# A change to a kernel

A Trainium2 kernel in Tile for eight cores. Each change is traced through the code before it is run; then its result is given, and at the end why.

## The inputs

From the reference program:

~~~python
D_MODEL = 2048
BATCH = 1
SEQ = 256
DEPTH = 2
BLOCK_Q = 128
RMS_EPS = 1e-6
ROPE_THETA = 10000.0
MASK_VALUE = -1e30
DA_HEADS = 8
DA_QK_DIM = 128
DA_V_DIM = 2 * DA_QK_DIM
DA_WIDTH = DA_HEADS * DA_V_DIM
LAMBDA_STD = 0.1
SB_HEADS = 16
SB_HEAD_DIM = 128
SB_WIDTH = SB_HEADS * SB_HEAD_DIM
SEGMENT_SIZES = (
    2 * DA_HEADS * DA_QK_DIM,
    2 * DA_HEADS * DA_QK_DIM,
    DA_WIDTH,
    DA_WIDTH,
    SB_WIDTH,
    SB_WIDTH,
    SB_WIDTH,
    SB_WIDTH,
    D_MODEL,
    D_MODEL,
)
IN_COLS = sum(SEGMENT_SIZES)
kernel_name = "hybrid_diffattn_stickbreaking_gated"
_drawn_inputs = setup_float32
def setup_float32(seed: int = 0) -> dict:
    key = jax.random.key(0)
    ks = jax.random.split(key, 13)
    f32 = jnp.float32
    x = jax.random.normal(ks[0], (BATCH, SEQ, D_MODEL), f32)
    norm_gain = 1.0 + 0.02 * jax.random.normal(ks[1], (DEPTH, D_MODEL), f32)
    w_in = jax.random.normal(ks[2], (DEPTH, D_MODEL, IN_COLS), f32) * D_MODEL ** -0.5
    qk_q_gain = 1.0 + 0.02 * jax.random.normal(ks[3], (DEPTH, DA_QK_DIM), f32)
    qk_k_gain = 1.0 + 0.02 * jax.random.normal(ks[4], (DEPTH, DA_QK_DIM), f32)
    lambda_q1 = LAMBDA_STD * jax.random.normal(ks[5], (DEPTH, DA_QK_DIM), f32)
    lambda_k1 = LAMBDA_STD * jax.random.normal(ks[6], (DEPTH, DA_QK_DIM), f32)
    lambda_q2 = LAMBDA_STD * jax.random.normal(ks[7], (DEPTH, DA_QK_DIM), f32)
    lambda_k2 = LAMBDA_STD * jax.random.normal(ks[8], (DEPTH, DA_QK_DIM), f32)
    subln_gain = 1.0 + 0.02 * jax.random.normal(ks[9], (DEPTH, DA_V_DIM), f32)
    w_branch_a = jax.random.normal(ks[10], (DEPTH, DA_WIDTH, D_MODEL), f32) * DA_WIDTH ** -0.5
    w_branch_b = jax.random.normal(ks[11], (DEPTH, SB_WIDTH, D_MODEL), f32) * SB_WIDTH ** -0.5
    w_out = jax.random.normal(ks[12], (DEPTH, D_MODEL, D_MODEL), f32) * D_MODEL ** -0.5
    return {"x": x, "norm_gain": norm_gain, "w_in": w_in,
            "qk_q_gain": qk_q_gain, "qk_k_gain": qk_k_gain,
            "lambda_q1": lambda_q1, "lambda_k1": lambda_k1,
            "lambda_q2": lambda_q2, "lambda_k2": lambda_k2,
            "subln_gain": subln_gain, "w_branch_a": w_branch_a,
            "w_branch_b": w_branch_b, "w_out": w_out}
def setup_float32(seed=0):
    import zlib
    import numpy as np
    out = dict(_drawn_inputs(seed))
    spreads = {}
    factors = {'norm_gain': 3.514,
     'qk_q_gain': 8.0,
     'qk_k_gain': 8.0,
     'lambda_k2': 7.793,
     'subln_gain': 8.0}
    for name, (base, spread) in spreads.items():
        noise = np.random.default_rng([zlib.crc32(name.encode()), seed]).standard_normal(out[name].shape)
        drawn = base * np.exp(spread * noise) if base else spread * noise
        out[name] = __import__('jax').numpy.asarray(drawn.astype(out[name].dtype))
    for name, factor in factors.items():
        out[name] = (out[name] * factor).astype(out[name].dtype)
    return out
def setup_inputs():
    return {k: jnp.asarray(v).astype(jnp.bfloat16) for k, v in setup_float32(0).items()}
~~~

## The kernel

This version passes the check below. Parts that the changes do not touch are left out, as marked.

~~~python
import math
import ml_dtypes
import numpy as np
import concourse.bass as bass
from concourse import mybir
F32 = mybir.dt.float32
F32R = mybir.dt.float32r
F16 = mybir.dt.float16
BF = mybir.dt.bfloat16
I32 = mybir.dt.int32
AF = mybir.ActivationFunctionType
OP = mybir.AluOpType
# ... lines 13 to 21 left out
NEG = -1e30
# ... lines 23 to 26 left out
        "w_branch_a": (None, None, c),
        "w_branch_b": (None, None, c),
        "w_out": (None, None, c),
    }
def _tables():
# ... lines 32 to 40 stand in the diff
    causal = np.where(i[None, :] <= i[:, None], 0.0, NEG).astype(np.float32)
# ... lines 42 to 50 stand in the diff
    f32c, bfc = _consts()
    const_np = nc.inline_tensor(f32c, name="const_mats")
    const_bf = nc.inline_tensor(bfc, name="const_bf")
    nc.scalar.preload_act_table_set("natural_log_exp_and_others")
    from contextlib import ExitStack
    with ExitStack() as st:
        one = st.enter_context(tc.tile_pool(name="one", bufs=1))
        wp = st.enter_context(tc.tile_pool(name="wp", bufs=16))
        tp2 = st.enter_context(tc.tile_pool(name="tp2", bufs=6))
        w32p = st.enter_context(tc.tile_pool(name="w32p", bufs=4))
        wk = st.enter_context(tc.tile_pool(name="wk", bufs=1))
        wk2 = st.enter_context(tc.tile_pool(name="wk2", bufs=2))
        sm = st.enter_context(tc.tile_pool(name="sm", bufs=4))
        ps = st.enter_context(tc.tile_pool(name="ps", bufs=1, space=bass.MemoryType.PSUM))
        def ptile(tag, shape=(128, 512), dt=F32, bufs=2):
            return ps.tile(list(shape), dt, tag=tag, name=tag, bufs=bufs)
        hg16 = [one.tile([128, 8, 256], F16, name=f"hg16_{b}") for b in range(2)]
        hg32 = [one.tile([128, 8, 257], F32R, name=f"hg32_{b}") for b in range(2)]
        gua = [one.tile([128, 8, 256], F16, name=f"gua{b}") for b in range(2)]
        gub = [one.tile([128, 8, 256], F16, name=f"gub{b}") for b in range(2)]
        gy = [one.tile([128, 8, 256], F16, name=f"gy{b}") for b in range(2)]
        gx = [t[:].bitcast(BF) for t in gua]
        G = [list(range(8))]
        NS = 4 * 3 + 4 + 2 + 2
        shared = [t[:] for grp in (hg16, hg32, gua, gub, gy) for t in grp]
        cc = st.enter_context(tc.collective(replica_groups=G, shared_outs=shared, sems=NS))
        st.enter_context(tc.manual_schedule(engines={PE, SP, POOL}))
        sems = list(cc.sems)
        def bcast(dst, src):
            s = sems.pop(0)
# ... lines 81 to 106 stand in the diff
            )
            nc.sync.dma_start(grow2[2:6, :], ins["subln_gain"].rearrange("l (j p) -> (l j) p", p=128))
            for i, name in enumerate(("lambda_q1", "lambda_q2", "lambda_k1", "lambda_k2")):
                nc.sync.dma_start(grow2[6 + 2 * i : 8 + 2 * i, :], ins[name][:, :])
            nc.sync.dma_start(
                xo_in[:], ins["x"][0][:, bass.ds(pid * 256, 256)].rearrange("(b p) n -> p b n", p=128)
            )
        def seg_load(l, a, b2, nm, gate):
            tiles = []
            for i in range(4):
                t = wp.tile([128, 4, 512], BF, tag="w", name=f"w{nm}{l}_{i}")
# ... lines 118 to 129 left out
        W = [{}, {}]
        def load(l, nm, gate=False):
            if nm in SEG:
                W[l][nm] = seg_load(l, *SEG[nm], nm, gate)
                return
            W[l][nm] = []
            if nm == "ab":
                for i in range(4):
                    t = wp.tile([128, 2, 4, 256], BF, tag="w", name=f"wab{l}_{i}")
                    for j, n2 in enumerate(("w_branch_b", "w_branch_a")):
                        nc.sync.dma_start(
                            t[:, j], ins[n2][l][i * 512 : (i + 1) * 512, :].rearrange("(k p) n -> p k n", p=128)
                        )
                    W[l][nm].append(t)
            else:
                for i in range(2):
                    t = wp.tile([128, 8, 256], BF, tag="w", name=f"wo{l}_{i}")
                    for j in range(2):
                        nc.sync.dma_start(
                            t[:, j * 4 : (j + 1) * 4],
                            ins["w_out"][l][i * 1024 + j * 512 : i * 1024 + (j + 1) * 512, :].rearrange(
                                "(k p) n -> p k n", p=128
                            ),
                        )
                    W[l][nm].append(t)
        def convert0():
            W[0]["qk32"] = []
            for i in range(4):
                t = w32p.tile([128, 4, 512], F32R, tag="w32", name=f"w32_0_{i}")
                w = W[0]["qk"][i]
# ... lines 160 to 183 stand in the diff
        gown = g2T[:, 0:2]
        growf = one.tile([32, 128], F32, name="growf")
        grow2f = one.tile([14, 128], F32, name="grow2f")
        epst = one.tile([128, 1], F32, name="epst")
        nc.vector.memset(epst[:], EPS)
        xoT = [one.tile([128, 256], F32, name=f"xoT{b}") for b in range(2)]
        NR = {}
        rstd, rp, eprp, ss, diag = {}, {}, {}, {}, {}
        def prep(b):
            ss[b] = sm.tile([128, 2], F32, tag="ss0", name="ss0")
            junk = tp2.tile([128, 256], BF, tag="t2k", name="junk")
            nc.scalar.activation(junk[:, 0:256], xt[b][:, 0:256], AF.Square, accum_out=ss[b][:, 0:1])
            v = sm.tile([128, 1], F32, tag="v0", name="v0")
            nc.vector.tensor_scalar(v[:], ss[b][:, 0:1], 1.0 / 256, EPS, OP.mult, OP.add)
            nc.scalar.activation(v[:], v[:], AF.Ln)
            rs = sm.tile([128, 1], F32, tag="rs0", name="rs0")
            nc.scalar.activation(rs[:], v[:], AF.Exp, scale=-0.5)
            r = one.tile([128, 1], F32, name=f"rp{b}")
# ... lines 202 to 212 stand in the diff
            for i in idx:
                tp = ptile("tr")
                for k in range(4):
                    kk = i * 4 + k
                    nc.tensor.matmul(
# ... lines 218 to 231 stand in the diff
            nc.scalar.activation(junkl[:, 0:1792], xt[b][:, 256:2048], AF.Square, accum_out=ss[b][:, 1:2])
            e = one.tile([128, 1], F32, name=f"eprp{b}")
            nc.vector.tensor_scalar(e[:], r[:], r[:], EPS, OP.mult, OP.mult)
            eprp[b] = e
            sv = sm.tile([128, 1], F32, tag="sv", name="sv")
            nc.vector.tensor_tensor(sv[:], ss[b][:, 0:1], ss[b][:, 1:2], OP.add)
            nc.vector.tensor_scalar(sv[:], sv[:], r[:], r[:], OP.mult, OP.mult)
            nc.vector.tensor_scalar(sv[:], sv[:], 1.0 / 2048, e[:], OP.mult, OP.add)
            nc.scalar.activation(sv[:], sv[:], AF.Ln)
            rd = one.tile([128, 1], F32, name=f"rstd0_{b}")
            nc.scalar.activation(rd[:], sv[:], AF.Exp, scale=-0.5)
            rstd[0, b] = rd
        def rows(l, b):
# ... lines 245 to 267 stand in the diff
                li = 0.8 - 0.6 * math.exp(-0.3 * l)
                nlam[l] = one.tile([128, 1], F32, name=f"nlam{l}")
                nc.vector.tensor_tensor(nlam[l][:], le[:, 2 + l : 3 + l], le[:, l : l + 1], OP.subtract)
                nc.vector.tensor_scalar(nlam[l][:], nlam[l][:], li, None, OP.subtract)
                nsg[l] = one.tile([128, 2], F32, name=f"nsg{l}")
                nc.vector.tensor_scalar(nsg[l][:], g2T[:, 2 + 2 * l : 4 + 2 * l], li - 1.0, None, OP.mult)
        def own_x():
            for b in range(2):
                tp = ptile("tr")
                for j in range(2):
                    nc.tensor.matmul(
                        tp[:, j * 128 : (j + 1) * 128], xo_in[:, b, j * 128 : (j + 1) * 128], idb, start=True, stop=True
                    )
                nc.vector.tensor_copy(xoT[b][:], tp[:, 0:256])
        CT, ST, nsg, nlam = {}, {}, {}, {}
        def tables(l):
# ... lines 284 to 305 stand in the diff
                        start=(k == 0 and g == 0), stop=(k == 15 and g == 3), skip_group_check=True,
                    )
            return p
        KT, SKT, V = {}, {}, {}
        for l in range(2):
            KT[l] = wk.tile([128, 2, 256], F32, tag="KT", name="KT")
            SKT[l] = wk.tile([128, 2, 256], F16, tag="SKT", name="SKT")
            V[l] = wk.tile([128, 2, 512], F16, tag="V", name="V")
        class Blk:
# ... lines 315 to 321 stand in the diff
                for i in range(4):
                    for t in blks:
# ... lines 324 to 329 stand in the diff
            def R(s):
                l, b = s.l, s.b
                sred = sm.tile([128, 1], F32, tag="sred", name="sred")
                nc.vector.tensor_reduce(
                    sred[:], hg32[b][:, :, 256:257].bitcast(F32).rearrange("p r o -> p (r o)"), AX.X, OP.add
                )
                nc.vector.tensor_scalar(sred[:], sred[:], -1.0 / 2048, eprp[b][:], OP.mult, OP.add)
                nc.scalar.activation(sred[:], sred[:], AF.Ln)
                rd = one.tile([128, 1], F32, name=f"rstd1_{b}")
                nc.scalar.activation(rd[:], sred[:], AF.Exp, scale=-0.5)
                rstd[l, b] = rd
                rows(l, b)
            def QP(s):
# ... lines 343 to 357 left out
                qn = tp2.tile([128, 4, 128], F32, tag="t2k", name="qn")
# ... lines 359 to 362 left out
                ta = tp2.tile([128, 4, 128], F32, tag="t2k", name="ta")
                tb = tp2.tile([128, 4, 128], F32, tag="t2k", name="tb")
                def v4(t):
                    return t[:].rearrange("p (i m) d -> p i m d", i=2)
                ct, sn = CT[l, b], ST[l, b]
                nc.vector.tensor_tensor(
                    v4(ta), v4(qn), ct[:].unsqueeze(2).to_broadcast([128, 2, 2, 128]), OP.mult
                )
                for lo, ro in ((0, 64), (64, 0)):
                    nc.vector.tensor_tensor(
                        v4(tb)[:, :, :, lo : lo + 64], v4(qn)[:, :, :, ro : ro + 64],
                        sn[:, :, lo : lo + 64].unsqueeze(2).to_broadcast([128, 2, 2, 64]), OP.mult,
                    )
                nc.vector.tensor_tensor(ta[:], ta[:], tb[:], OP.add)
                s.qr = ta
# ... lines 378 to 384 stand in the diff
            def DS(s):
                l, b, N, kT = s.l, s.b, s.nk * 128, KT[s.l]
                sc = ptile("sc")
                scv = sc[:, 0 : 2 * N].rearrange("p (m k) -> p m k", m=2)
                for m in range(2):
                    nc.tensor.matmul(scv[:, m, :], s.qT[:, m, :], kT[:, m, 0:N], start=(m == 0), stop=False,
                                     skip_group_check=True)
                    nc.tensor.matmul(scv[:, m, b * 128 : N], idb, mcaus, start=False, stop=(m == 1),
                                     skip_group_check=True)
                mx = sm.tile([128, 2], F32, tag="mx", name="mx")
                nc.vector.tensor_reduce(mx[:], scv, AX.X, OP.max, negate=True)
                pr = tp2.tile([128, 2, 256], F32, tag="t2k", name="pr")
# ... lines 397 to 401 left out
                rc = sm.tile([128, 2], F32, tag="rc", name="rc")
                nc.vector.reciprocal(rc[:], s2[:])
                nc.vector.tensor_scalar(pr[:, 1, 0:N], pr[:, 1, 0:N], rc[:, 1:2], nlam[l][:], OP.mult, OP.mult)
                s.a16 = wk2.tile([128, 256], F16, tag="a16", name="a16")
                nc.vector.scalar_tensor_tensor(
                    s.a16[:, 0:N], pr[:, 0, 0:N], rc[:, 0:1], pr[:, 1, 0:N], OP.mult, OP.add
                )
            def AT(s):
                N = s.nk * 128
                tp = ptile("tr", (128, 512), F16)
                for kt in range(s.nk):
# ... lines 413 to 420 stand in the diff
                s.sqT = wk2.tile([128, 2, 128], F16, tag="sqT", name="sqT")
                nc.vector.scalar_tensor_tensor(
                    s.sqT[:], p[:, 0:256].rearrange("p (m t) -> p m t", m=2), -SCALE, nr, OP.mult, OP.mult
                )
                nc.vector.scalar_tensor_tensor(
                    SKT[s.l][:, :, s.tok], p[:, 256:512].rearrange("p (m t) -> p m t", m=2), -1.0, nr, OP.mult, OP.mult
                )
            def SS(s):
                b, nk, N, skT = s.b, s.nk, s.nk * 128, SKT[s.l]
                s.sc = sc = ptile("sc")
                scv = sc[:, 0 : 2 * N].rearrange("p (h k q) -> p h k q", h=2, k=nk)
                for h in range(2):
                    for kt in range(nk):
                        diag = kt == b
                        nc.tensor.matmul(
                            scv[:, h, kt], skT[:, h, kt * 128 : (kt + 1) * 128], s.sqT[:, h, :],
                            start=(h == 0 and kt == 0), stop=False, skip_group_check=True,
                        )
                        if diag:
                            nc.tensor.matmul(scv[:, h, kt], idb, mstrict, start=False, stop=(h == 1),
                                             skip_group_check=True)
                zc = tp2.tile([128, 512], F32, tag="t2k", name="zc")
# ... lines 443 to 466 stand in the diff
            def OUT(s):
                nk, vv = s.nk, V[s.l]
                wv = s.wT[:, 0 : 2 * nk * 128].rearrange("p (h k q) -> p h k q", h=2, k=nk)
                s.ov = ov = ptile("ov", bufs=1)
                for h in range(2):
                    for kt in range(nk):
                        nc.tensor.matmul(
                            ov[:, 256 + h * 128 : 384 + h * 128], vv[:, kt, 256 + h * 128 : 384 + h * 128],
                            wv[:, h, kt], start=(kt == 0), stop=(kt == nk - 1),
                        )
                for j in range(2):
                    for kt in range(nk):
                        nc.tensor.matmul(
                            ov[:, j * 128 : (j + 1) * 128], vv[:, kt, j * 128 : (j + 1) * 128],
                            s.aT[:, kt * 128 : (kt + 1) * 128], start=(kt == 0), stop=(kt == nk - 1),
                        )
                s.oj = wk.tile([128, 256], F32R, tag="oj", name="oj")
                nc.scalar.activation(s.oj[:], ov[:, 0:256], AF.Square)
            def RO(s):
                tp = ptile("tr")
                for j in range(2):
                    nc.tensor.matmul(tp[:, 0:128], mean256[:], s.oj[:, j * 128 : (j + 1) * 128], start=(j == 0),
                                     stop=(j == 1))
                ro = wk.tile([128, 128], F32, tag="ro", name="ro")
                nc.scalar.activation(ro[:], tp[:, 0:128], AF.Ln, bias=epst[:])
                nc.scalar.activation(ro[:], ro[:], AF.Exp, scale=-0.5)
                s.on = wk.tile([128, 2, 128], F32, tag="on", name="on")
                nc.vector.tensor_tensor(
                    s.on[:], s.ov[:, 0:256].rearrange("p (j t) -> p j t", j=2),
                    ro[:].unsqueeze(1).to_broadcast([128, 2, 128]), OP.mult,
                )
            def sig(s, p, out):
                z = tp2.tile([128, 512], F32, tag="t2k", name="z")
                nc.vector.tensor_tensor(
                    z[:].rearrange("p (g t) -> p g t", g=4), p[:].rearrange("p (g t) -> p g t", g=4),
                    NR[s.l, s.b][:, 0:1, :].to_broadcast([128, 4, 128]), OP.mult,
                )
                nc.vector.tensor_scalar(out[:], z[:], 40.0, None, OP.min)
                nc.scalar.activation(out[:], out[:], AF.Exp)
# ... lines 506 to 513 stand in the diff
                nc.vector.scalar_tensor_tensor(
                    s.sz[:, 256:512], z[:, 256:512], -1.0, nz[:, 256:512], OP.mult, OP.mult
                )
                for j in range(2):
                    nc.vector.scalar_tensor_tensor(
                        s.sz[:, j * 128 : (j + 1) * 128], z[:, j * 128 : (j + 1) * 128], nsg[s.l][:, j : j + 1],
# ... lines 520 to 534 stand in the diff
                b, wt = s.b, W[s.l]["ab"]
                p = ptile("pj", bufs=3)
                for i, src in enumerate((gub, gua)):
                    if i == 1 and mid:
                        mid()
                    for k in range(16):
                        for j in range(2):
                            nc.tensor.matmul(
                                p[:, i * 256 + j * 128 : i * 256 + (j + 1) * 128],
                                wt[k // 4][:, i, k % 4, j * 128 : (j + 1) * 128], chunk(src[b], k),
                                start=(i == 0 and k == 0 and j == 0), stop=(i == 1 and k == 15 and j == 1),
                                skip_group_check=True,
                            )
                yt = tp2.tile([128, 512], F32, tag="t2k", name="yt")
# ... lines 549 to 552 left out
            def Bh(s, j):
                b, wt = s.b, W[s.l]["ab"]
                p = ptile("pj", bufs=3)
# ... lines 556 to 561 left out
                yt = tp2.tile([128, 2, 128], F32, tag="t2k", name="yt")
# ... lines 563 to 569 left out
            def O(s):
                b, wt = s.b, W[s.l]["o"]
                p = ptile("pj", bufs=3)
                for k in range(16):
                    for j in range(2):
                        nc.tensor.matmul(
                            p[:, j * 128 : (j + 1) * 128], wt[k // 8][:, k % 8, j * 128 : (j + 1) * 128],
                            chunk(gy[b], k), start=(k == 0 and j == 0), stop=(k == 15 and j == 1),
                            skip_group_check=True,
                        )
                nc.vector.tensor_tensor(xoT[b][:], p[:, 0:256], xoT[b][:], OP.add)
                xs = wk.tile([128, 2, 128], F32, tag="xs", name="xs")
                nc.vector.scalar_tensor_tensor(
                    xs[:], xoT[b][:].rearrange("p (j t) -> p j t", j=2), -1.0,
                    NR[0, b][:, 1:2, :].to_broadcast([128, 2, 128]), OP.mult, OP.mult,
                )
                pay = wk.tile([128, 256], F16, tag="payx", name="payx")
# ... lines 587 to 598 stand in the diff
                    nc.tensor.matmul(tp[:, 0:1], s.xq[:, j], nones[:, 0:1], start=(j == 0), stop=(j == 1))
                nc.vector.tensor_copy(s.pay32[:, 256:257].bitcast(F32), tp[:, 0:1])
                bcast(hg32[s.b][:], s.pay32[:])
            def F(s, halves):
                b, wt = s.b, W[s.l]["o"]
                n = 256 // halves
                ps_ = [ptile("pj", bufs=3) for _ in range(halves)]
# ... lines 606 to 612 stand in the diff
                for hf, p in enumerate(ps_):
                    for k in order:
                        nc.tensor.matmul(
                            p[:, 0:n], chunk(gy[b], k), wt[k // 8][:, k % 8, hf * n : (hf + 1) * n],
                            start=False, stop=(k == 15), skip_group_check=True,
                        )
                    xf = wk2.tile([128, 256], BF, tag="xf", name="xf")
                    nc.vector.tensor_copy(xf[:, 0:n], p[:, 0:n])
                    bcast(gx[b][:, :, hf * n : (hf + 1) * n], xf[:, 0:n])
                nc.sync.dma_start(
                    outs[0][0, b * 128 : (b + 1) * 128, :].rearrange("p (r f) -> p r f", r=8), gx[b]
                )
# ... lines 625 to 709 stand in the diff
        c0.F(1)
        c1.F(2)
~~~

## The check

Each version is built for the chip and then run in the instruction-level simulator with its race detector on. The run must end, and the outputs must be finite and agree with the reference within bounds. A version can fail by a data race, a semaphore race, a deadlock, NaN or inf, wrong values, a read of memory that it has not written, or a refusal by the build. The simulator fills memory that was never written with NaN and refuses most reads of bytes that still belong to an earlier tile. Tile gives a tile its slot at its first write; tiles of one tag take their slots in the order in which the code first writes them, while other ready work may be reordered; a deadlock over slots is found when the kernel is built.

## Change 1, to the kernel above

~~~diff
--- before.py
+++ after.py
@@ -32,9 +32,8 @@
     d = 128
     inv = np.exp(-(np.arange(0, d, 2, dtype=np.float32) / d) * np.float32(math.log(10000.0))).astype(np.float32)
     ang = np.arange(256, dtype=np.float32)[:, None] * inv[None, :]
-    cos, sin = np.cos(ang).astype(np.float32), np.sin(ang).astype(np.float32)
-    t = np.stack([np.concatenate([cos, cos], 1), np.concatenate([-sin, sin], 1)], 1)
-    return np.ascontiguousarray(t.reshape(2, 128, 2, 128).transpose(1, 0, 2, 3)).astype(np.float32)
+    t = np.stack([np.cos(ang), np.sin(ang)], 1).astype(np.float32)
+    return np.ascontiguousarray(t.reshape(2, 128, 2, 64).transpose(1, 0, 2, 3)).astype(np.float32)
 def _consts():
     i = np.arange(128)
     ident = np.eye(128, dtype=np.float32)
@@ -42,9 +41,8 @@
     strict_t = np.where(i[:, None] < i[None, :], 0.0, NEG).astype(np.float32)
     tri = np.where(i[:, None] >= i[None, :], -1.0, 0.0).astype(np.float32)
     ones = -np.ones((128, 128), np.float32)
-    f32 = np.ascontiguousarray(np.stack([ident, tri, ones], 1))
-    bf = np.ascontiguousarray(np.stack([ident, causal, strict_t], 1)).astype(ml_dtypes.bfloat16)
-    return f32, bf
+    bf = np.ascontiguousarray(np.stack([ident, causal, strict_t, tri, ones], 1)).astype(ml_dtypes.bfloat16)
+    return ident, bf
 def kernel(tc, ins, outs):
     nc = tc.nc
     cos_sin = nc.inline_tensor(_tables(), name="rope_tables")
@@ -81,26 +79,29 @@
             inc = cc.remote_dma_broadcast_einops(dst, src, remote_sem=s, repeat="R p f -> S p R f")
             cc.wait_inc(s, inc, acquire=[dst])
         xt = [wp.tile([128, 2048], BF, tag="w", name=f"xt{b}") for b in range(2)]
-        cm = one.tile([128, 3, 128], F32, name="cm")
-        bmat = one.tile([128, 3, 128], BF, name="bmat")
+        ident = one.tile([128, 128], F32, name="ident")
+        bmat = one.tile([128, 5, 128], BF, name="bmat")
+        nones = one.tile([128, 128], F32, name="nones")
+        warm = wk.tile([128, 512], BF, tag="sz", name="warm")
+        nc.vector.memset(warm[:], 0.0)
+        nc.vector.memset(nones[:], -1.0)
         grow = one.tile([32, 128], BF, name="grow")
         grow2 = one.tile([14, 128], BF, name="grow2")
-        cs = one.tile([128, 2, 2, 128], F32, name="cs")
+        cs = one.tile([128, 2, 2, 64], F32, name="cs")
         xo_in = one.tile([128, 2, 256], BF, name="xo_in")
         gains = one.tile([128, 2, 256], BF, name="gains")
         nc.scalar.dma_start(grow[:], ins["norm_gain"].rearrange("l (k p) -> (l k) p", p=128))
-        nc.scalar.dma_start(cm[:, 0, :], const_np[:, 0, :])
-        for b in range(2):
-            for lo, hi in ((0, 256), (256, 1024), (1024, 2048)):
-                nc.sync.dma_start(xt[b][:, lo:hi], ins["x"][0, b * 128 : (b + 1) * 128, lo:hi])
+        nc.scalar.dma_start(ident[:], const_np[:, :])
+        for b, lo, hi in ((0, 0, 256), (0, 256, 1024), (1, 0, 256), (0, 1024, 2048), (1, 256, 2048)):
+            nc.sync.dma_start(xt[b][:, lo:hi], ins["x"][0, b * 128 : (b + 1) * 128, lo:hi])
         pid = nc.sync.partition_id()
-        def load_late():
+        def load_gains():
             for i, name in enumerate(("qk_q_gain", "qk_k_gain")):
                 nc.sync.dma_start(
                     gains[:, i, :], ins[name].rearrange("l c -> (l c)").unsqueeze(0).to_broadcast([128, 256])
                 )
             nc.sync.dma_start(cs[:], cos_sin[:, :, :, :])
-            nc.sync.dma_start(cm[:, 1:3, :], const_np[:, 1:3, :])
+        def load_late():
             nc.sync.dma_start(bmat[:], const_bf[:, :, :])
             nc.sync.dma_start(
                 grow2[0:2, :], ins["norm_gain"][1, bass.ds(pid * 256, 256)].rearrange("(j p) -> j p", p=128)
@@ -160,24 +161,25 @@
                 nc.vector.tensor_copy(t[:, 0, :], w[:, 0, :])
                 nc.gpsimd.tensor_copy(t[:, 3, :], w[:, 3, :])
                 for k in (1, 2):
-                    nc.scalar.copy(t[:, k, :], w[:, k, :])
+                    a = nc.scalar.copy(t[:, k, :], w[:, k, :])
+                with tc.issue_after(a.ins):
+                    prep16(0, i)
                 W[0]["qk32"].append(t)
-        def convert1(*idx):
-            gate = sm.tile([128, 1], F32, tag="gate", name="gate")
-            nc.gpsimd.memset(gate[:], 1.0)
-            for i in idx:
+            return a
+        def convert1(after_act, after_dve):
+            W[1]["qk32"] = []
+            for i in range(4):
                 t = w32p.tile([128, 4, 512], F32R, tag="w32", name=f"w32_1_{i}")
                 w = W[1]["qk"][i]
-                for k in range(4):
-                    if k % 2:
-                        nc.scalar.activation(t[:, k, :], w[:, k, :], AF.Copy, scale=gate[:])
-                    else:
-                        nc.vector.tensor_scalar(t[:, k, :], w[:, k, :], gate[:], None, OP.mult)
-                W[1].setdefault("qk32", []).append(t)
-        ident = cm[:, 0, :]
+                with tc.issue_after(after_act.ins), tc.issue_after(after_dve.ins):
+                    for k in range(4):
+                        if k % 2:
+                            nc.scalar.copy(t[:, k, :], w[:, k, :])
+                        else:
+                            nc.vector.tensor_copy(t[:, k, :], w[:, k, :])
+                W[1]["qk32"].append(t)
         id16 = one.tile([128, 128], F16, name="id16")
-        idb, mcaus, mstrict = bmat[:, 0, :], bmat[:, 1, :], bmat[:, 2, :]
-        tri, nones = cm[:, 1, :], cm[:, 2, :]
+        idb, mcaus, mstrict, tri, nonesb = (bmat[:, i, :] for i in range(5))
         mean256 = one.tile([128, 128], F32R, name="mean256")
         gT = one.tile([128, 16], F32, name="gT")
         g2T = one.tile([128, 14], F32, name="g2T")
@@ -202,11 +204,11 @@
             nc.vector.tensor_scalar(r[:].bitcast(I32), rs[:].bitcast(I32), 0x7F800000, None, OP.bitwise_and)
             rp[b] = r
             dg = wk2.tile([128, 128], BF, tag="diag", name="diag")
-            nc.vector.tensor_scalar(dg[:], ident, r[:], None, OP.mult)
+            nc.vector.tensor_scalar(dg[:], ident[:], r[:], None, OP.mult)
             if b == 0:
                 nc.vector.tensor_copy(growf[:], grow[:])
                 gps = ptile("ov", bufs=1)
-                nc.tensor.transpose(gps[:, 0:32], growf[:], cm[0:32, 0, 0:32])
+                nc.tensor.transpose(gps[:, 0:32], growf[:], ident[0:32, 0:32])
                 nc.vector.tensor_copy(gT[:], gps[:, 0:16])
             diag[b] = dg
         def flip(b, *idx):
@@ -218,14 +220,22 @@
                         tp[:, k * 128 : (k + 1) * 128], xt[b][:, kk * 128 : (kk + 1) * 128], diag[b][:],
                         start=True, stop=True,
                     )
+                if b == 0 and i % 2:
+                    for k in range(4):
+                        kk = i * 4 + k
+                        nc.scalar.activation(
+                            hg32[b][:, kk // 2, (kk % 2) * 128 : (kk % 2) * 128 + 128],
+                            tp[:, k * 128 : (k + 1) * 128], AF.Copy, scale=gT[:, kk : kk + 1],
+                        )
+                    continue
                 nc.vector.tensor_tensor(
                     hg32[b][:, 2 * i : 2 * i + 2, 0:256].rearrange("p r (j t) -> p r j t", j=2),
                     tp[:].rearrange("p (r j t) -> p r j t", r=2, j=2),
                     gT[:, i * 4 : i * 4 + 4].rearrange("p (r j) -> p r j", r=2).unsqueeze(3)
                     .to_broadcast([128, 2, 2, 128]), OP.mult,
                 )
-        def prep16(b):
-            for i in range(4):
+        def prep16(b, *idx):
+            for i in idx:
                 nc.scalar.copy(hg16[b][:, 2 * i : 2 * i + 2, :], hg32[b][:, 2 * i : 2 * i + 2, 0:256].bitcast(F32))
         def exact(b):
             r = rp[b]
@@ -245,23 +255,23 @@
             n = 2 if l == 0 else 1
             dg = wk2.tile([128, 2, 128], F32, tag="dgr", name="dgr")
             for i, c in enumerate((rstd[l, b], rp[b])[:n]):
-                nc.vector.tensor_scalar(dg[:, i], ident, c[:], None, OP.mult)
+                nc.vector.tensor_scalar(dg[:, i], ident[:], c[:], None, OP.mult)
             tp = ptile("tr")
-            nc.tensor.matmul(tp[:, 0 : n * 128], nones, dg[:, 0:n], start=True, stop=True)
+            nc.tensor.matmul(tp[:, 0 : n * 128], nones[:], dg[:, 0:n], start=True, stop=True)
             NR[l, b] = one.tile([128, n, 128], F32, name=f"NR{l}{b}")
             nc.vector.tensor_copy(NR[l, b][:], tp[:, 0 : n * 128].rearrange("p (n t) -> p n t", n=n))
         def late_consts():
-            nc.vector.tensor_copy(id16[:], ident)
-            nc.vector.tensor_scalar(mean256[:], nones, -1.0 / 256, None, OP.mult)
+            nc.vector.tensor_copy(id16[:], ident[:])
+            nc.vector.tensor_scalar(mean256[:], nones[:], -1.0 / 256, None, OP.mult)
             nc.vector.tensor_copy(grow2f[:], grow2[:])
             gps = ptile("ov", bufs=1)
-            nc.tensor.transpose(gps[:, 0:14], grow2f[:], cm[0:14, 0, 0:14])
+            nc.tensor.transpose(gps[:, 0:14], grow2f[:], ident[0:14, 0:14])
             nc.vector.tensor_copy(g2T[:], gps[:, 0:14])
             lp = sm.tile([128, 4], F32, tag="lp", name="lp", bufs=1)
             nc.vector.tensor_tensor(lp[:], g2T[:, 6:10], g2T[:, 10:14], OP.mult)
             return gps, lp
         def late_consts2(gps, lp):
-            nc.tensor.matmul(gps[:, 16:20], nones, lp[:], start=True, stop=True)
+            nc.tensor.matmul(gps[:, 16:20], nones[:], lp[:], start=True, stop=True)
             le = sm.tile([128, 4], F32, tag="le", name="le", bufs=1)
             nc.scalar.activation(le[:], gps[:, 16:20], AF.Exp, scale=-1.0)
             for l in range(2):
@@ -284,22 +294,29 @@
             gf = sm.tile([128, 2, 128], F32, tag="gf", name="gf", bufs=1)
             nc.gpsimd.tensor_scalar(gf[:, 0], gains[:, 0, l * 128 : (l + 1) * 128], SCALE, None, OP.mult)
             nc.gpsimd.tensor_copy(gf[:, 1], gains[:, 1, l * 128 : (l + 1) * 128])
+            gfn = sm.tile([128, 2, 64], F32, tag="gfn", name="gfn", bufs=1)
+            nc.gpsimd.tensor_scalar(gfn[:], gf[:, :, 64:128], -1.0, None, OP.mult)
             for b in range(2):
                 CT[l, b] = one.tile([128, 2, 128], F32, name=f"CT{l}{b}")
                 ST[l, b] = one.tile([128, 2, 128], F32, name=f"ST{l}{b}")
                 for i in range(2):
-                    nc.gpsimd.tensor_tensor(CT[l, b][:, i, :], cs[:, b, 0, :], gf[:, i], OP.mult)
-                    nc.gpsimd.tensor_tensor(ST[l, b][:, i, 0:64], cs[:, b, 1, 0:64], gf[:, i, 64:128], OP.mult)
-                    nc.gpsimd.tensor_tensor(ST[l, b][:, i, 64:128], cs[:, b, 1, 64:128], gf[:, i, 0:64], OP.mult)
+                    nc.gpsimd.tensor_tensor(
+                        CT[l, b][:, i, :].rearrange("p (h d) -> p h d", h=2), gf[:, i].rearrange("p (h d) -> p h d", h=2),
+                        cs[:, b, 0:1, :].to_broadcast([128, 2, 64]), OP.mult,
+                    )
+                    nc.gpsimd.tensor_tensor(ST[l, b][:, i, 0:64], cs[:, b, 1, :], gfn[:, i], OP.mult)
+                    nc.gpsimd.tensor_tensor(ST[l, b][:, i, 64:128], cs[:, b, 1, :], gf[:, i, 0:64], OP.mult)
         def h16(b, k):
             return hg16[b][:, k // 2, (k % 2) * 128 : (k % 2) * 128 + 128]
         def h32(b, k):
             return hg32[b][:, k // 2, (k % 2) * 128 : (k % 2) * 128 + 128]
         def chunk(t, k):
             return t[:, k // 2, (k % 2) * 128 : (k % 2) * 128 + 128]
-        def projT(b, wt):
+        def projT(b, wt, mid=None):
             p = ptile("pj", bufs=3)
             for k in range(16):
+                if mid and k in mid:
+                    mid[k]()
                 for g in range(4):
                     nc.tensor.matmul(
                         p[:, g * 128 : (g + 1) * 128], wt[k // 4][:, k % 4, g * 128 : (g + 1) * 128], h16(b, k),
@@ -315,7 +332,7 @@
             def __init__(s, l, b):
                 s.l, s.b, s.nk = l, b, b + 1
                 s.tok = slice(b * 128, (b + 1) * 128)
-            def Q(s, *others, pre=None):
+            def Q(s, *others, pre=None, mid=None):
                 blks = (s,) + others
                 for t in blks:
                     t.qp = ptile("pj", bufs=3)
@@ -324,6 +341,8 @@
                         if pre:
                             pre(i, t.b)
                         for k in range(4 * i, 4 * i + 4):
+                            if mid and k in mid:
+                                mid[k]()
                             nc.tensor.matmul(
                                 t.qp[:], h32(t.b, k), W[s.l]["qk32"][i][:, k % 4, :], start=(k == 0), stop=(k == 15)
                             )
@@ -378,7 +397,7 @@
             def QT(s):
                 tp = ptile("tr")
                 for g in range(4):
-                    nc.tensor.transpose(tp[:, g * 128 : (g + 1) * 128], s.qr[:, g], ident)
+                    nc.tensor.transpose(tp[:, g * 128 : (g + 1) * 128], s.qr[:, g], ident[:])
                 s.qT = wk2.tile([128, 2, 128], F32, tag="qT", name="qT")
                 nc.vector.tensor_copy(s.qT[:], tp[:, 0:256].rearrange("p (m t) -> p m t", m=2))
                 nc.scalar.copy(KT[s.l][:, :, s.tok], tp[:, 256:512].rearrange("p (m t) -> p m t", m=2))
@@ -413,8 +432,21 @@
                     nc.tensor.transpose(tp[:, kt * 128 : (kt + 1) * 128], s.a16[:, kt * 128 : (kt + 1) * 128], id16[:])
                 s.aT = wk2.tile([128, 256], F16, tag="aT", name="aT")
                 nc.vector.tensor_copy(s.aT[:, 0:N], tp[:, 0:N])
-            def K(s):
-                s.kp = projT(s.b, W[s.l]["sqk"])
+            def K(s, mid=None):
+                s.kp = projT(s.b, W[s.l]["sqk"], mid)
+            def K2(s, o, mid):
+                s.kp, o.kp = ptile("pj", bufs=3), ptile("sc")
+                for i in range(4):
+                    if i in mid:
+                        mid[i]()
+                    for t in (s, o):
+                        for k in range(4 * i, 4 * i + 4):
+                            for g in range(4):
+                                nc.tensor.matmul(
+                                    t.kp[:, g * 128 : (g + 1) * 128], W[s.l]["sqk"][i][:, k % 4, g * 128 : (g + 1) * 128],
+                                    h16(t.b, k), start=(k == 0 and g == 0), stop=(k == 15 and g == 3),
+                                    skip_group_check=True,
+                                )
             def KP(s):
                 p = s.kp
                 nr = NR[s.l, s.b][:, 0:1, :].to_broadcast([128, 2, 128])
@@ -443,24 +475,31 @@
                 nc.vector.tensor_scalar(zc[:, 0 : 2 * N], sc[:, 0 : 2 * N], 40.0, None, OP.min)
                 nc.scalar.activation(zc[:, 0 : 2 * N], zc[:, 0 : 2 * N], AF.Exp)
                 nc.scalar.activation(zc[:, 0 : 2 * N], zc[:, 0 : 2 * N], AF.Ln, bias=1.0)
-                s.spt = tp2.tile([128, 512], F32, tag="t2k", name="spt")
-                nc.vector.tensor_tensor(s.spt[:, 0 : 2 * N], zc[:, 0 : 2 * N], sc[:, 0 : 2 * N], OP.max)
+                nc.vector.tensor_tensor(zc[:, 0 : 2 * N], zc[:, 0 : 2 * N], sc[:, 0 : 2 * N], OP.max)
+                s.spt = tp2.tile([128, 2, 512], BF, tag="t2k", name="spt")
+                nc.scalar.copy(s.spt[:, 0, 0 : 2 * N], zc[:, 0 : 2 * N])
+                nc.vector.tensor_tensor(
+                    s.spt[:, 1, 0 : 2 * N], zc[:, 0 : 2 * N], s.spt[:, 0, 0 : 2 * N], OP.subtract
+                )
             def SC(s):
                 nk, N, sc = s.nk, s.nk * 128, s.sc
                 scv = sc[:, 0 : 2 * N].rearrange("p (h k q) -> p h k q", h=2, k=nk)
-                spv = s.spt[:, 0 : 2 * N].rearrange("p (h k q) -> p h k q", h=2, k=nk)
-                for h in range(2):
-                    for kt in range(nk):
-                        nc.tensor.matmul(scv[:, h, kt], tri, spv[:, h, kt], start=False, stop=False,
-                                         skip_group_check=True)
-                        if kt == 0 and nk == 2:
-                            nc.tensor.matmul(scv[:, h, 0], nones, spv[:, h, 1], start=False, stop=False,
+                for part in range(2):
+                    spv = s.spt[:, part, 0 : 2 * N].rearrange("p (h k q) -> p h k q", h=2, k=nk)
+                    for h in range(2):
+                        for kt in range(nk):
+                            nc.tensor.matmul(scv[:, h, kt], tri, spv[:, h, kt], start=False, stop=False,
                                              skip_group_check=True)
+                            if kt == 0 and nk == 2:
+                                nc.tensor.matmul(scv[:, h, 0], nonesb, spv[:, h, 1], start=False, stop=False,
+                                                 skip_group_check=True)
                 s.wT = wk.tile([128, 512], F16, tag="wT", name="wT")
                 nc.scalar.activation(s.wT[:, 0 : 2 * N], sc[:, 0 : 2 * N], AF.Exp)
-            def Vp(s):
+            def Vp(s, mid=None):
                 p = ptile("pj", bufs=3)
                 for k in range(16):
+                    if mid and k in mid:
+                        mid[k]()
                     nc.tensor.matmul(p[:], h16(s.b, k), W[s.l]["v"][k // 4][:, k % 4, :], start=(k == 0),
                                      stop=(k == 15))
                 nc.scalar.activation(V[s.l][:, s.b, :], p[:], AF.Copy, scale=rstd[s.l, s.b][:])
@@ -506,8 +545,8 @@
                 nc.scalar.activation(out[:], out[:], AF.Ln, bias=1.0)
                 nc.scalar.activation(out[:], out[:], AF.Exp, scale=-1.0)
                 return z
-            def Z(s):
-                p = projT(s.b, W[s.l]["z"])
+            def Z(s, mid=None):
+                p = projT(s.b, W[s.l]["z"], mid)
                 nz = tp2.tile([128, 512], F32, tag="t2k", name="nz")
                 z = s.sig(p, nz)
                 s.sz = wk.tile([128, 512], F32, tag="sz", name="sz")
@@ -520,15 +559,20 @@
                         nz[:, j * 128 : (j + 1) * 128], OP.mult, OP.mult,
                     )
             def U(s):
+                s.Ub()
+                s.Ua()
+            def Ub(s):
                 b = s.b
                 pay = wk.tile([128, 256], F16, tag="payb", name="payb")
                 nc.vector.tensor_tensor(pay[:], s.ov[:, 256:512], s.sz[:, 256:512], OP.mult)
                 bcast(gub[b][:], pay[:])
+            def Ua(s):
+                b = s.b
                 pay = wk.tile([128, 256], F16, tag="paya", name="paya")
                 nc.vector.tensor_tensor(pay[:], s.on[:].rearrange("p j t -> p (j t)"), s.sz[:, 0:256], OP.mult)
                 bcast(gua[b][:], pay[:])
-            def Gt(s):
-                p = projT(s.b, W[s.l]["g"])
+            def Gt(s, mid=None):
+                p = projT(s.b, W[s.l]["g"], mid)
                 s.gg = wk.tile([128, 512], F32, tag="gg", name="gg")
                 s.sig(p, s.gg)
             def B(s, mid=None):
@@ -587,12 +631,12 @@
                 s.pay32 = wk.tile([128, 257], F32R, tag="payx32", name="payx32")
                 for j in range(2):
                     nc.scalar.activation(pay[:, j * 128 : (j + 1) * 128], xs[:, j], AF.Copy, scale=gown[:, j : j + 1])
-                    nc.vector.tensor_scalar(
+                    s.last_dve = nc.vector.tensor_scalar(
                         s.pay32[:, j * 128 : (j + 1) * 128], xs[:, j], gown[:, j : j + 1], None, OP.mult
                     )
                 bcast(hg16[b][:], pay[:])
                 s.xq = wk.tile([128, 2, 128], F32, tag="xq", name="xq")
-                nc.scalar.activation(s.xq[:], xs[:], AF.Square)
+                s.last_act = nc.scalar.activation(s.xq[:], xs[:], AF.Square)
             def OS(s):
                 tp = ptile("tr")
                 for j in range(2):
@@ -606,7 +650,7 @@
                 for j in range(2):
                     hf = j * halves // 2
                     nc.tensor.matmul(
-                        ps_[hf][:, j * 128 - hf * n : (j + 1) * 128 - hf * n], xoT[b][:, j * 128 : (j + 1) * 128], ident,
+                        ps_[hf][:, j * 128 - hf * n : (j + 1) * 128 - hf * n], xoT[b][:, j * 128 : (j + 1) * 128], ident[:],
                         start=(j == 0 or halves == 2), stop=False, skip_group_check=True,
                     )
                 order = list(range(0, 16, 2)) + list(range(1, 16, 2))
@@ -625,85 +669,81 @@
         a0, a1, c0, c1 = Blk(0, 0), Blk(0, 1), Blk(1, 0), Blk(1, 1)
         load(0, "qk")
         junkl = wp.tile([128, 2048], BF, tag="w", name="junkl")
-        load_late()
+        load_gains()
+        wps = ptile("ov", bufs=1)
+        for _ in range(9):
+            nc.tensor.matmul(wps[:], warm[:, 0:128], warm[:], start=True, stop=True)
         prep(0)
         flip(0, 0, 1, 2, 3)
         prep(1)
-        convert0()
-        exact(0)
-        exact(1)
+        last = convert0()
+        with tc.issue_after(last.ins):
+            exact(0)
+            exact(1)
+            prep16(1, 0, 1, 2, 3)
         def pre(i, b):
             if (i, b) == (0, 0):
                 flip(1, 0, 1)
             if (i, b) == (0, 1):
                 flip(1, 2, 3)
-        for nm in ("sqk", "v", "z", "g", "ab", "o"):
+        load(0, "sqk")
+        load_late()
+        for nm in ("v", "z", "g", "ab", "o"):
             load(0, nm)
         tables(0)
         a0.Q(a1, pre=pre)
-        prep16(0)
-        prep16(1)
         a0.QP()
-        a0.K()
-        rows(0, 0)
-        rows(0, 1)
+        lc = []
+        a0.K2(a1, {3: lambda: (rows(0, 0), rows(0, 1))})
         a0.KP()
+        a1.KP()
         a1.QP()
-        a1.K()
-        a1.KP()
         tables(1)
-        lc = late_consts()
-        a0.SS()
-        a0.QT()
+        a0.Vp({2: a0.SS, 8: lambda: (a0.QT(), lc.extend(late_consts())), 14: a1.QT})
         late_consts2(*lc)
-        a0.Vp()
-        a1.QT(); a0.DS(); a0.SC(); a1.SS()
-        a1.Vp()
-        a1.DS(); a0.AT(); a0.OUT(); a1.SC()
-        a0.Z()
-        a0.RO(); a0.U(); a1.AT()
+        a1.SS()
+        a0.DS()
+        a1.Vp({6: lambda: (a0.SC(), a1.DS()), 13: a0.AT})
         own_x()
+        a0.OUT()
+        a1.SC()
+        a0.Z({3: a0.RO, 8: a1.AT})
+        a0.U()
         a1.Z()
         a1.OUT()
-        a0.Gt()
-        a1.RO(); a1.U()
+        a0.Gt({5: a1.RO})
+        a1.U()
         for nm in ("sqk", "qk", "v"):
             load(1, nm)
-        convert1(0, 1)
         a0.B()
         a1.Gt()
         a0.O()
+        convert1(a0.last_act, a0.last_dve)
         a1.B(a0.OS)
         load(1, "z", True)
-        convert1(2, 3)
         c0.K()
         c0.R()
         a1.O()
         c0.KP()
         c0.SS()
-        c0.Q()
-        a1.OS()
-        for nm in ("g", "ab", "o"):
-            load(1, nm, nm == "g")
+        c0.Q(mid={8: lambda: (a1.OS(), [load(1, nm, nm == "g") for nm in ("g", "ab", "o")]), 12: c0.SC})
         c0.QP()
         c0.Vp()
-        c0.SC()
-        c0.QT()
-        c1.K()
-        c1.R(); c1.KP()
-        c0.DS(); c1.SS()
-        c1.Vp()
-        c0.AT(); c0.OUT(); c1.SC()
-        c1.Q()
-        c0.RO(); c1.QP()
-        c0.Z()
+        c1.K({8: c0.QT})
+        c1.R()
+        c1.KP()
+        c0.DS()
+        c1.Q(mid={6: c1.SS, 13: c0.AT})
+        c1.QP()
+        c1.Vp({4: c0.OUT, 10: c0.RO, 12: c1.SC})
+        c0.Z({7: c1.QT})
         c0.U()
-        c0.Gt()
-        c1.QT(); c1.DS()
-        c1.Z()
-        c1.AT(); c1.OUT()
+        c1.DS()
+        c0.Gt({11: c1.AT})
+        c1.OUT()
+        c1.Z({4: c1.RO})
+        c1.U()
         c0.B()
-        c1.RO(); c1.U()
         c1.Gt()
         c1.Bh(0)
         c1.Bh(1)
~~~

### Trace

1. Hunks in order.
- `_tables`/`cs`: rope halves of 64, `cs` [128,2,2,64].
- `_consts`: `ident` alone in F32; `tri` and ones move to `bmat` (5 slices, BF).
- Tiles: `ident`, `nones` (memset), `warm` (tag `sz`); x loads reordered; `load_gains` split from `load_late`.
- `convert0` calls `prep16(0, i)` and returns an instruction; `convert1` uses `issue_after`.
- `flip`: ACT writes the odd chunks of block 0. `prep16` takes indices.
- `tables`: adds `gfn`.
- `projT`, `Q`, `K`, `Vp`, `Z`, `Gt`: `mid` hooks. `K2` puts one result in a `sc` bank.
- `SS`/`SC`: `spt` becomes two BF parts, tag `t2k`.
- `U` splits; `O` keeps its last instructions.
- Main order: `prep16(1, ...)`, `SS`, `DS`, `SC`, `QT`, `AT` and others move.

2. Rope tables. Old row 1 held [-sin, sin]. Now `ST[..., 0:64]` is sin times `gfn` (gf[64:128] times -1), and `ST[..., 64:128]` is sin times gf[0:64]: the same products. CT multiplies both 64-halves of `gf` by the broadcast cos row. All operands are in SBUF on POOL, which is legal.

3. Constants. Who writes `nones` before `rows`? `nc.vector.memset(nones[:], -1.0)`, in full. `mean256` is -1 times -1/256, unchanged. `ident` arrives by `nc.scalar.dma_start(ident[:], const_np[:, :])`, matching the returned [128,128]. `bmat` is loaded by `load_late()`, moved after `load(0, "sqk")`. Its first readers are in `SS`, later in the code. The gains and `cs` loads precede `tables(0)`.

4. Space per partition: `cm` 1536 becomes `ident` 512 plus `nones` 512; `bmat` 768 becomes 1280; `cs` 2048 becomes 1024; `gfn` adds 512. The net of these is -512 bytes. `warm` is 1024 bytes in a 2048-byte `sz` slot, and `spt` is 2·512·2 = 2048 bytes, the old size. No growth.

5. Warm-up. `wps` is an `ov` bank, bufs=1; nine matmuls write it from a zeroed `warm`. The next `ov` tile is `gps` in `prep(0)`, whose transpose follows on PE. Nothing reads `wps`, so its release needs only those matmuls. The tag `sz` is next written by `Z`, long after.

6. The two-part `spt`: part 0 is bf16(zc), part 1 is zc minus part 0, rounded to bf16. `tri` and `nonesb` hold only 0 and -1, exact in bf16, and PSUM accumulates in F32. The sum of both parts loses about 2^-16 relative, so the split is sound numerically. Both matmul operands are BF, legal.

7. `prep16` on block 0. `convert0` calls `prep16(0, i)` for i = 0..3; it reads `hg32[0][:, 2i:2i+2, 0:256]`. `flip(0, 0, 1, 2, 3)` stands earlier: even i by one DVE write, odd i by four ACT writes covering kk = 4i..4i+3, that is r = 2i and 2i+1. All bytes are written.

8. `prep16` on block 1. Who writes `hg32[1]` before `prep16(1, 0, 1, 2, 3)`? The printed order is `prep(0)`, `flip(0, ...)`, `prep(1)`, `convert0()`, `exact(0)`, `exact(1)`, `prep16(1, ...)`. The only layer-0 writer is `flip(1, ...)`, reached through `pre`, and `pre` runs inside `a0.Q(a1, pre=pre)`, further down. Before the change `prep16(1)` came after that call. Dependencies follow code order, so the later flip gets a write-after-read edge and the copy reads bytes nothing has written. Its result feeds `a1.kp`, V, z and g for block 1. This is a definite fault if a simulation starts; unwritten memory holds NaN there.

9. `K2` and the `sc` banks. PSUM tags: `pj` 3, `tr` 2, `sc` 2, `ov` 1, total 8, every bank. `a1.kp` takes one `sc` bank and is freed by `a1.KP()`, which is placed before the first `SS`. That part closes.

10. Next `sc` tiles, in code order. `a0.Vp({2: a0.SS, ...})` writes the first: `s.sc = sc = ptile("sc")`. Its last users are in `a0.SC`: matmuls with `start=False`, then the Exp into `s.wT`. After `late_consts2` comes `a1.SS()`, taking the second, held until `a1.SC()`. Then `a0.DS()` asks for a third through `sc = ptile("sc")`.

11. Can either holder go first? `a0.SC` is in `a1.Vp({6: lambda: (a0.SC(), a1.DS()), ...})`, after `a0.DS()`; `a1.SC()` is after `a0.OUT()`, later still. Bufs is the default 2. `manual_schedule(engines={PE, SP, POOL})` puts PE in code order, so the first score matmul of `a0.DS` stands ahead of both `SC` groups on PE. It needs a slot whose release needs matmuls behind it. The cycle: DS matmul, release of `a0.sc`, `a0.SC` matmuls, PE order, DS matmul.

12. Was that cycle absent before? The old order was `a0.SS()`, `a0.DS()`, `a0.SC()`, `a1.SS()`: at the third tile (`a1.SS`) both `a0.DS` and `a0.SC` are ahead on PE, so a slot frees. At `a1.DS`, only `a1.sc` is held. At most two are held at once, so the difference lies in the moved `a1.SS`.

13. Layer 1 for comparison: `c0.SS`, `c0.SC` (in `c0.Q` at k=12), `c0.DS`, `c1.SS`, `c1.DS` after `c1.SC` (in `c1.Vp` at 12). At most two are held. The layer-1 order holds.

14. `t2k`, 6 slots, around the same place: `a0.ta` and `a1.ta` are freed by the two QTs in `a0.Vp`; `a0.spt` and `a1.spt` are live, plus one `zc` or `pr`. Within 6.

15. `convert1`: `after_act` and `after_dve` are recorded in `a0.O`, which is called first. `W[1]["qk32"]` is set there and read by `c0.Q`, later. The `w32p` slots of layer 0 were released by `a0.Q`, all of it earlier. No cycle.

16. Weighing. Two faults stand: the early read of `hg32[1]` (step 8) and three live `sc` tiles over two banks (steps 10-11). The read would surface in simulation, unless tracing rejects a tile read before its write; `hg32` is handed to the collective through `shared_outs`, so its storage exists independently of that. The slot cycle is certain in the fixed PE order and is found when the kernel is built, ahead of any simulated read. The forecast is a deadlock over the `sc` slots, with the unwritten read of `hg32[1]` behind it.

Verdict before the run: it deadlocks (chance of passing: 2 in 100).

### Result

The version deadlocked.

~~~text
concourse.bass_interp.DeadlockException: Deadlock detected!
Tile sc_753 (needed by I-754, InstMatmult from kernel.py::409) is waiting for a slot of tag 'sc' (without tag= or offset=, a tile's tag is its name) of pool 'ps' (bufs=2); all of that tag's slots are held by sc_673, sc_738.
Tile wo0_0_372 (needed by I-373, InstDMACopy from kernel.py::149) is waiting for a slot of tag 'w' of pool 'wp' (bufs=16); all of that tag's slots are held by wab0_0_360, wab0_1_363, wab0_2_366, wab0_3_369, wg0_0_348, wg0_1_351, wg0_2_354, wg0_3_357, wv0_0_324, wv0_1_327, wv0_2_330, wv0_3_333, wz0_0_336, wz0_1_339, wz0_2_342, wz0_3_345.
If the tiles on a line above must be live at the same time, raise bufs= for their tag or give some of them another tag.
Core 0, ins I-374, InstDMACopy from kernel.py::149 deadlocked waiting for instruction I-373, InstDMACopy from kernel.py::149 to start in instruction I-374
Core 0, ins I-376, InstDMACopy from kernel.py::149 deadlocked waiting for instruction I-374, InstDMACopy from kernel.py::149 to start in instruction I-376
Core 0, ins I-755, InstMatmult from kernel.py::411 deadlocked waiting for instruction I-754, InstMatmult from kernel.py::409 to start in instruction I-755
Core 0, ins I-756, InstMatmult from kernel.py::409 deadlocked waiting for instruction I-755, InstMatmult from kernel.py::411 to start in instruction I-756
Core 0, ins I-757, InstMatmult from kernel.py::411 deadlocked waiting for instruction I-755, InstMatmult from kernel.py::411 to start in instruction I-757
Core 0, ins I-757, InstMatmult from kernel.py::411 deadlocked waiting for instruction I-756, InstMatmult from kernel.py::409 to start in instruction I-757
Core 0, ins I-759, InstTensorReduce from kernel.py::414 deadlocked waiting for instruction I-755, InstMatmult from kernels/tile_
~~~

## Trying a fix

Steps 10 and 11 hold: `sc_753` is the tile of `a0.DS`, first written by I-754; `sc_673` and `sc_738` belong to `a0.SS` and `a1.SS`. `wo0_0_372` only queues behind. The cut message hides step 8's fault; order both: `a0.DS` before `a1.SS`, `prep16(1, ...)` after its flips.

~~~diff
--- before.py
+++ after.py
@@ -681,5 +681,4 @@
             exact(0)
             exact(1)
-            prep16(1, 0, 1, 2, 3)
         def pre(i, b):
             if (i, b) == (0, 0):
@@ -693,4 +692,5 @@
         tables(0)
         a0.Q(a1, pre=pre)
+        prep16(1, 0, 1, 2, 3)
         a0.QP()
         lc = []
@@ -702,6 +702,6 @@
         a0.Vp({2: a0.SS, 8: lambda: (a0.QT(), lc.extend(late_consts())), 14: a1.QT})
         late_consts2(*lc)
+        a0.DS()
         a1.SS()
-        a0.DS()
         a1.Vp({6: lambda: (a0.SC(), a1.DS()), 13: a0.AT})
         own_x()
~~~

The softmax of `a0.DS` frees its bank without a later matmul, so `a1.SS` gets it. `a0.SC` then frees the first bank ahead of `a1.DS`; two `sc` tiles are held at most. The copies into `hg16[1]` now follow every layer-0 flip, and their readers in `K2` come later. No tile grows and `t2k` stays within six. The risk left is an ordering hidden in left-out lines, or a bound on the values from the bf16 parts. Chance of passing: 82 in 100.

The patched version passed the check.

The pass bears out that the two reorders together cure both faults for the check; neither was run alone, and the patched version was not run on a chip. The change loses two of its moves: `a1.SS` no longer stands ahead of `a0.DS` on PE, and `prep16(1, ...)` again follows `a0.Q(a1, pre=pre)`. "The cut message hides" is wrong: the stopped build hid step 8's fault. The `t2k` count rests partly on left-out lines of `QP` and `DS`, so it is likely.

## Why change 1 failed

The rule comes from the code and the message: where no slot of the tag is free, an engine held in code order must not request one if the release of every holder sits behind the request on that engine. The old kernel was protected by `a0.DS(); a0.SC(); a1.SS()`.

The second fault has its own rule. Dependencies follow code order, so a read traced before the only writer of its bytes never waits for it. Calling `prep16(1)` after `a0.Q(a1, pre=pre)`, where `pre` runs the flips, protected that read.

On a chip. The build stops while the instructions are being ordered, so no program exists and nothing reaches a chip.

The trace in hindsight. The forecast was right, and by the true cause. Steps 10 and 11 decided it, and step 12 names the moved `a1.SS` correctly.

The byte sums of step 4 recount to -512, and the eight PSUM banks of step 9 recount too.

The first result settles the slot doubt alone. Step 8's read of `hg32[1]` before `flip(1, ...)` stands in the code but never ran, as the build stopped first. The patched version orders that read after its writers and passes, which agrees with step 8 without testing it alone. The remark in step 16 that tracing might reject that read was a guess.

To carry over. When a reorder moves the stages of two interleaved blocks on an engine kept in code order, list the live tiles of each tag at every new request and, where no slot is free, check that the release of one needs nothing that stands behind the request on that engine. For each moved read, check also that its writers are called earlier, those reached through a hook included.
